# A change to a kernel

A Trainium2 kernel in Tile. Each change is traced through the code before it is run; then its result is given, and at the end why.

## The inputs

From the reference program:

~~~python
D_MODEL = 1024
BATCH = 1
SEQ = 256
DEPTH = 2
N_A_LAYERS = DEPTH // 2
N_B_LAYERS = DEPTH - N_A_LAYERS
POOL_WINDOWS = (2, 4, 8, 16)
N_POOL_GROUPS = len(POOL_WINDOWS)
POOL_GROUP = D_MODEL // N_POOL_GROUPS
HEAD_DIM = 64
N_HEADS = D_MODEL // HEAD_DIM
MOBA_BLOCK = 256
MOBA_TOPK = 3
Q_BLOCK = 128
NUM_BUCKETS = 32
MAX_DISTANCE = 128
D_FF = -(-8 * D_MODEL // (3 * 256)) * 256
EPS = 1e-6
DEPTH_2 = 1
CTX_LEN = 256
GRID_W = 64
HG_HEADS = 4
HG_DK = 128
HG_DV = 128
HG_KEY_WIDTH = HG_HEADS * HG_DK
HG_WIDTH = HG_HEADS * HG_DV
HG_CHUNK = 16
CM_CHUNK = 128
CM_GROUPS = 4
CM_WIDTH = 512
CM_GROUP_DIM = CM_WIDTH // CM_GROUPS
ROWS_PER_CHUNK = CM_CHUNK // GRID_W
SPLIT_IDX = (HG_KEY_WIDTH, 2 * HG_KEY_WIDTH, 3 * HG_KEY_WIDTH, 3 * HG_KEY_WIDTH + HG_WIDTH,
             3 * HG_KEY_WIDTH + 2 * HG_WIDTH, 3 * HG_KEY_WIDTH + 2 * HG_WIDTH + 2 * CM_WIDTH)
D_IN = 3 * HG_KEY_WIDTH + 2 * HG_WIDTH + 2 * CM_WIDTH + 2 * D_MODEL
N_EXPERTS = 64
TOP_K = 8
def setup_inputs(seed=0):
    out = dict(first_inputs(seed))
    for name, value in second_inputs(seed + 1).items():
        if name != "x":
            out[name + "_2"] = value
    return out
def setup_inputs(seed=0):
    import zlib
    import numpy as np
    out = dict(_drawn_inputs(seed))
    spreads = {}
    factors = {'ctx_2': 4.952,
     'c_ctx_2': 5.013,
     'g_post_ffn_2': 4.032,
     'lb_logits_2': 6.733,
     'g_hgrn_out_2': 2.775,
     'cm_ln_b_2': 5.651}
    for name, (base, spread) in spreads.items():
        noise = np.random.default_rng([zlib.crc32(name.encode()), seed]).standard_normal(out[name].shape)
        drawn = base * np.exp(spread * noise) if base else spread * noise
        out[name] = jnp.asarray(drawn.astype(out[name].dtype))
    for name, factor in factors.items():
        out[name] = (out[name] * factor).astype(out[name].dtype)
    return out
~~~

## The kernel

This version passes the check below. Parts that the changes do not touch are left out, as marked.

~~~python
from contextlib import ExitStack
import numpy as np
import concourse.bass as bass
import concourse.tile as tile
from concourse import mybir
from concourse.bass import ds
F32 = mybir.dt.float32
F32R = mybir.dt.float32r
BF = mybir.dt.bfloat16
I32 = mybir.dt.int32
AF = mybir.ActivationFunctionType
ALU = mybir.AluOpType
AX = mybir.AxisListType
ET = mybir.EngineType
PSUM = bass.MemoryType.PSUM
DRAM = bass.MemoryType.DRAM
D = 1024
T = 256
NF = 22
TAIL = 2
EPS = 1e-6
BIG = 1.0e30
N_EX = 64
CAP = 64
NLIST = 32
NEX = 11
NEX2 = 8
NFIX = 8
UNITS = "FFFFSSMHMSMMHMSMMHMSMMMHSMMM"
ROOM = {"F": (2, 64), "H": (1, 128), "M": (2, 64), "S": (4, 32)}
NUNIT = len(UNITS)
def column_plan():
    count = {k: UNITS.count(k) * ROOM[k][0] for k in "HMS"}
    assert sum(count.values()) == N_EX - NFIX and 2 * UNITS[:NFIX // 2].count("F") == NFIX
    at = {"H": 0, "M": count["H"], "S": count["H"] + count["M"]}
    cols, first = [], []
    for k in UNITS[NFIX // 2:]:
        first.append(len(cols))
        for _ in range(ROOM[k][0]):
            cols.extend((at[k], s) for s in range(0, ROOM[k][1], 64))
            at[k] += 1
    return cols, first, count["H"], count["H"] + count["M"]
COLS, FIRST_COL, RANK_M, RANK_S = column_plan()
NCOL = len(COLS)
CTX_UNITS = [(n, b) for n in ("cff", "cfb", "chi") for b in range(4)]
CTX_0 = 7
CTX_AT = list(range(CTX_0, CTX_0 + 8))
def weight_plan():
    plan = []
    def ffn(l):
        for fb in range(NF):
            plan.extend([("gate", l, fb), ("up", l, fb)])
            if 0 <= fb - 1 < NF - TAIL:
                plan.append(("down", l, fb - 1))
            if l == 1 and fb in CTX_AT:
                plan.append(CTX_UNITS[CTX_AT.index(fb)])
        plan.extend(("down", l, f) for f in range(NF - TAIL, NF))
    ffn(0)
    for n in ("k", "v", "q", "o"):
        plan.extend((n, b) for b in range(8))
    ffn(1)
    plan.extend(CTX_UNITS[len(CTX_AT):])
    for n, k in (("ff", 4), ("fb", 4), ("hq", 4), ("hi", 4), ("cv", 4), ("cu", 4), ("hg", 4), ("ga", 8), ("gb", 8)):
        plan.extend((n, b) for b in range(k))
    for b in range(4):
        plan.extend([("wa", b), ("wb", b)])
    plan.extend(("out", b) for b in range(8))
    return plan
PLAN = weight_plan()
GB_LOADS = (0, 0, 1, 1, 1, 3, 2, 2)
MERGE_LOADS = (2, 3, 3, 3, 4, 4, 4, 5)
OUT_LOADS = (5, 5, 6, 6)
GU_AT = (4, 1, 1, 6)
POOL_FILLS, O_FILLS = ((), ((0, 0),), ((0, 1),)), ((), ((9, 0), (9, 1)), ())
F0_FILLS = (((6, 0), (6, 1)), ((7, 0), (7, 1)), ())
F0_SPLITS = (None, None, 0)
POOL_SPLITS = (0, None, 1)
O_SPLITS = (None, None, 0)
O_TAIL = 2
AH2 = 1
FIRST = (3, 3)
DOWN_AHEAD = (0, 1)
LAST_AHEAD = (0, 2)
HALF_FIRST = (2, 0)
NWARM, PM_ACT = 6, 2
MC_AT, LN_AT = (1, 3)
ADA_AT = ((10, (2, 2, 4)), (8, (12, 13, 15)), (11, (16, 17, 18)))
# ... lines 88 to 94 stand in the diff
        self.nland, self.nsplit, self.ahead, self.dahead = nland, nsplit, ahead, dahead
        self.nd = self.ns = self.nu = 0
        self.landed, self.split, self.lo = {}, {}, None
    def loads(self, upto):
        while self.nd <= min(upto, len(PLAN) - 1):
            t = self.pool.tile([128, 1024], F32, tag="land", bufs=self.nland, name="wland")
            self.K.nc.sync.dma_start(out=t, in_=self.src[self.nd])
            self.landed[self.nd] = t
            self.nd += 1
    def splits(self, upto):
        nc = self.K.nc
        while self.ns <= min(upto, len(PLAN) - 1):
            self.loads(self.ns + self.dahead)
            t = self.landed.pop(self.ns)
            h = self.pool.tile([128, 1024], F32R, tag="hi", bufs=self.nsplit, name="whi")
            l = self.pool.tile([128, 1024], F32R, tag="lo", bufs=self.nsplit, name="wlo")
            nc.scalar.copy(h, t)
            late = self.ns - PLAN.index(("ff", 0))
            eng = self.lo or (nc.vector if late < 0 or LO_PARTS[late] == "v" else nc.gpsimd)
            eng.tensor_tensor(l, t, h, op=ALU.subtract)
            self.split[self.ns] = (h, l)
            self.ns += 1
    def get(self, spec, ahead=None):
        assert PLAN[self.nu] == spec, (PLAN[self.nu], spec)
        self.splits(self.nu + (self.ahead if ahead is None else ahead))
        r = self.split.pop(self.nu)
        self.nu += 1
        return r
class Kern:
    def __init__(self, tc, A, dbg=None):
        self.tc, self.nc, self.A, self.dbg = tc, tc.nc, A, dbg
    def dump(self, name, ap):
        if self.dbg is not None and name in self.dbg:
            self.nc.sync.dma_start(out=self.A["dbg_" + name], in_=ap)
    def psw(self, shape=(128, 512)):
        return self.ps.tile(list(shape), F32, tag="w", bufs=2, name="pw")
    def pst(self, shape=(128, 512)):
        return self.ps.tile(list(shape), F32, tag="t", bufs=2, name="pt")
    def psa(self, shape=(128, 512)):
        return self.ps.tile(list(shape), F32, tag="acc", bufs=4, name="pa")
    def small(self, shape, tag, bufs, dt=F32):
        return self.per.tile(list(shape), dt, tag=tag, bufs=bufs, name=tag)
    def row(self, src, at, n, queue=None):
        t = self.per.tile([128, n], F32, tag="grow", bufs=3, name="row")
        (queue or self.nc.gpsimd).dma_start(out=t, in_=bass.AP(tensor=src.tensor, offset=src.offset + at, ap=[[0, 128], [1, n]]))
        return t
    def hT(self):
        t = self.per.tile([128, 2, 8, 256], F32R, tag="h16", name="hT")
        return t[:, 0], t[:, 1]
    def warm(self, func):
        self.nc.scalar.activation(self.small([128, 1], "warm", 2), self.eps, func)
    def square(self, src, ss):
        junk = self.small([128, 512], "junk", 1, BF)
        self.nc.scalar.activation(junk, src, AF.Square, accum_out=ss)
    def squares(self, src, ss):
        for h in range(2):
            self.square(src[h] if isinstance(src, list) else src[:, 512 * h:512 * h + 512], ss[:, h:h + 1])
    def new_ss(self):
        return [self.small([128, 2], "ss", 8) for _ in range(2)]
    def share(self, ss, n):
        self.nc.vector.tensor_scalar(ss[:, 0:1], ss[:, 0:1], 1.0 / n, EPS, op0=ALU.mult, op1=ALU.add)
    def rstd(self, ss, n, shared=False):
        if not shared:
            self.share(ss, n)
        return self.root(ss[:, 1:2], ss[:, 0:1], n)
    def root(self, v, b, n):
        nc = self.nc
        r = self.small([128, 1], "r", 8)
# ... lines 163 to 170 stand in the diff
            P.tensor_tensor(t, y, y, op=ALU.mult)
            P.tensor_tensor(t, t, v, op=ALU.mult)
            P.tensor_scalar(t, t, -0.5, 1.5, op0=ALU.mult, op1=ALU.add)
            P.tensor_tensor(y, y, t, op=ALU.mult)
    def scaled(self, src, r, g, h, sh=None, eng=None):
        nc = self.nc
        sl = slice(512 * h, 512 * h + 512)
        hx = self.small([128, 512], "hx", 3)
        nc.vector.scalar_tensor_tensor(hx, src[:, sl], r, g[:, sl], op0=ALU.mult, op1=ALU.mult)
        if sh is not None:
            (eng or nc.vector).tensor_tensor(hx, hx, sh[:, sl], op=ALU.add)
        return hx
    def t4(self, hx, c, h, dst):
        self.t4_parts(self.t4_flip(hx), c, h, dst)
    def t4_flip(self, hx, psum=None):
        pt = (psum or self.pst)([128, 4, 128])
        for k in range(4):
            self.nc.tensor.transpose(pt[:, k, :], hx[:, 128 * k:128 * k + 128], self.ident)
        return pt
    def t4_parts(self, pt, c, h, dst):
        hi, lo = dst
        o = (slice(None), slice(4 * h, 4 * h + 4), slice(128 * c, 128 * c + 128))
        self.nc.scalar.copy(hi[o], pt)
        self.nc.vector.tensor_tensor(lo[o], pt, hi[o], op=ALU.subtract)
    def fm(self, out, w, act, nk=8, off=0):
        wh, wl = w
        ah, al = act
        for p, (a, b) in enumerate(((wh, ah), (wl, ah), (wh, al))):
            for k in range(nk):
                o = off + 128 * k
                self.nc.tensor.matmul(out, a[:, o:o + 128], b[:, k, :], start=(p == 0 and k == 0),
                                      stop=(p == 2 and k == nk - 1))
    def tm(self, out, act, k, c, w, lo, n, first, last):
        wh, wl = w
        ah, al = act
        cs = slice(128 * c, 128 * c + 128)
        for p, (a, b) in enumerate(((ah, wh), (ah, wl), (al, wh))):
            self.nc.tensor.matmul(out, a[:, k, cs], b[:, lo:lo + n], start=(first and p == 0), stop=(last and p == 2))
    def rows_product(self, nm, act, n_units, tail=TAIL):
        acc = [[self.psa() for _ in range(2)] for _ in range(2)]
        head, at, ws = n_units - tail, [0], {}
        def step():
            b = at[0]
            if b < head:
                w = self.ws.get((nm, b))
                for c in range(2):
                    for nb in range(2):
                        self.tm(acc[c][nb], act, b, c, w, 512 * nb, 512, b == 0, False)
                at[0] += 1
            return b < head
        def rest(c, nb):
            for b in range(head, n_units):
                if b not in ws:
                    ws[b] = self.ws.get((nm, b), n_units - b)
            for b, w in ws.items():
                self.tm(acc[c][nb], act, b, c, w, 512 * nb, 512, False, b == n_units - 1)
            return acc[c][nb]
        return step, rest
    def boundary(self, rest, res, sums, root, half, hT, fills, ahead=1):
        self.ws.lo = self.nc.gpsimd
        hx, pt, late = {}, {}, []
        def flip(c, h):
            pt[c, h] = self.t4_flip(hx[c, h], self.psa if c else None)
        def parts(c, h):
            self.t4_parts(pt[c, h], c, h, hT)
        for nb in range(2):
            res(0, nb, rest(0, nb))
            sums(0, nb)
        acc = [rest(1, nb) for nb in range(2)]
        res(1, 0, acc[0])
        if ahead > 1:
            self.ws.splits(self.ws.nu + ahead - AH2)
        r = root(0)
        sums(1, 0)
        m = HALF_FIRST[len(fills[1])]
        for h in range(m):
            hx[0, h] = half(0, h, r)
        res(1, 1, acc[1])
        sums(1, 1)
        self.ws.splits(self.ws.nu + ahead)
# ... lines 251 to 267 left out
        self.ws.lo = None
        self.late = [lambda r=r: self.ada_post(*r) for r in late if r is not None]
    def boundary_early(self, rest, res, sums, root, half, hT, fills, splits):
        hx, pt = {}, {}
        def ahead(i):
            if splits[i] is not None:
                self.ws.splits(self.ws.nu + splits[i])
# ... lines 275 to 277 left out
        self.ws.lo = self.nc.gpsimd
# ... lines 279 to 309 left out
        self.ws.lo = None
# ... lines 311 to 332 left out
            self.per = per = ctx.enter_context(tc.tile_pool(name="per", bufs=1))
# ... lines 334 to 347 left out
                wp = ws_ctx.enter_context(tc.tile_pool(name="wp", bufs=1, side="left"))
# ... lines 349 to 379 left out
        at = 32 * (nb % 2)
# ... lines 381 to 413 left out
        at = {0: 1, 1: 0, 2: 4, 3: 5, 4: 6, 5: 7}[kind]
# ... lines 415 to 531 left out
    def ffn(self, l, inside):
# ... lines 533 to 536 left out
        for fb in range(NF):
# ... lines 538 to 540 left out
            if fb == NF - 1:
                self.ws.splits(self.ws.nu + LAST_AHEAD[l])
# ... lines 543 to 555 left out
        self.ws.lo = self.nc.gpsimd
        ws = [self.ws.get(("down", l, f), NF - f + DOWN_AHEAD[l]) for f in range(NF - TAIL, NF)]
# ... lines 558 to 600 left out
        slots = [0, 1, 3, 4, 7, 10, 13, 14, 16, 17, 18, 19, 20, 21]
# ... lines 602 to 728 left out
        self.ws.lo = nc.gpsimd
# ... lines 730 to 750 left out
    def second_ffn(self, p):
# ... lines 752 to 759 left out
        vv = [p.tile([128, 512], F32, tag="cv%d" % c, name="cv") for c in range(2)]
# ... lines 761 to 778 left out
        cs, cv = self.new_ss(), self.small([128, 3, 2], "cv", 1)
        def stats(c):
            self.squares(cx[:, c, :], cs[c])
            nc.vector.tensor_tensor(cv[:, 0, c:c + 1], cs[c][:, 0:1], cs[c][:, 1:2], op=ALU.add)
        def roots():
            nc.vector.tensor_scalar(cv[:, 0], cv[:, 0], 1.0 / 1024, EPS, op0=ALU.mult, op1=ALU.add)
            self.newton_rsqrt(cv[:, 0], cv[:, 1], cv[:, 2])
            cr.update((c, cv[:, 1, c:c + 1]) for c in range(2))
# ... lines 787 to 793 left out
        def unit(i, ahead=None):
            nm, b = CTX_UNITS[i]
# ... lines 796 to 798 left out
            w = self.ws.get((nm, b), ahead)
# ... lines 800 to 812 left out
        for nb, at in ADA_AT:
# ... lines 814 to 865 left out
        def root(c):
            V = nc.vector
            self.share(ss[c], 1024)
            t = self.small([128, 1], "r", 8)
            V.tensor_scalar(t, ss[c][:, 1:2], 1.0 / 1024, ss[c][:, 0:1], op0=ALU.mult, op1=ALU.add)
            V.tensor_scalar(t, t, EPS, None, op0=ALU.mult)
            V.scalar_tensor_tensor(t, sf[c][:, 0:1], 1.0 / 1024, t, op0=ALU.mult, op1=ALU.add)
# ... lines 873 to 877 left out
        self.boundary(rest, res, sums, root, lambda c, h, r: self.scaled(x[:, c, :], r, G1, h, sh1), self.hin, (
            [lambda: unit(first, 1), lambda: unit(first + 1, 0)],
            [lambda: unit(first + 2, 1)],
            [lambda: unit(first + 3, 0), lambda: self.ws.splits(self.ws.nu + 1)], [states]), 3)
# ... lines 882 to 884 left out
        self.dump("Sctx", self.S)
    def tile8(self, shape, dt=F32):
        return self.ep.tile(list(shape), dt, tag="ex", bufs=NEX, name="ex")
    def tile_ex(self):
        n = self.nex % (NEX + NEX2)
        self.nex += 1
        if n >= NEX:
            return self.ep2.tile([128, 2048], F32, tag="ex2", bufs=NEX2, name="ex2")
        return self.tile8([128, 2048])
    def mixer(self):
        nc, A = self.nc, self.A
        hT = self.hin
        mc = self.tile8([128, 2048])
        cs = mc[:, 0:1280].rearrange("p (a b) -> p a b", a=10)
        wst = mc[:, 1280:1792].rearrange("p (a b) -> p a b", a=4)
        gout = mc[:, 1792:1920]
        lb = self.tile8([128, 2, 2, 512])
        self.load_lb(lb)
        ln, bst = self.small([128, 1024], "grow", 3), self.small([128, 512], "grow", 3)
        lng, lnb = ln[:, 0:512], ln[:, 512:1024]
        def constants(nm, b):
            if b == MC_AT:
                nc.sync.dma_start(out=mc[:, 0:1920], in_=A["mcst"])
            if b == LN_AT:
                for t, src in ((lng, A["cm_ln_g"]), (lnb, A["cm_ln_b"]), (bst, A["bspat"])):
                    nc.sync.dma_start(out=t, in_=bass.AP(tensor=src.tensor, offset=src.offset, ap=[[0, 128], [1, 512]]))
        post_row = lambda i: self.row(self.rows, 1024 * i, 1024)
        def tmproj(nm, each=lambda nm, b: None):
            zs = [self.psa() for _ in range(2)]
            for b in range(4):
                w = self.ws.get((nm, b))
                for c in range(2):
                    for j in range(2):
                        self.tm(zs[c], hT, 2 * b + j, c, w, 512 * j, 512, b == 0 and j == 0, b == 3 and j == 1)
                each(nm, b)
            return zs
        kf = {}
        kft = [self.tile8([128, 2, 2, 512]) for _ in range(2)]
        def logs(d):
            for c in range(2):
                nc.scalar.activation(kf[d, c][1], kf[d, c][1], AF.Ln)
        for d, nm in enumerate(("ff", "fb")):
            zs = tmproj(nm, constants if d == 0 else lambda nm, b: None)
            self.later()
            for c in range(2):
                kf[d, c] = self.gates(zs[c], lb, d, kft[d][:, c])
            if d == 1:
                logs(0)
                logs(1)
        self.dump("kf", kf[0, 0][0])
        self.dump("lff", kf[0, 0][1])
        qv = self.tile8([128, 2, 1024])
        qT, vt = qv[:, 0].rearrange("p (h t) -> p h t", h=4), qv[:, 1].rearrange("p (c n) -> p c n", c=2)
        sgg = self.tile8([128, 2, 512])
        for b in range(4):
            ps = self.psa([128, 256])
            self.fm(ps, self.ws.get(("hq", b)), hT)
            self.silu2(qT[:, b, :], ps)
        vu = self.tile8([128, 2, 1024])
        vln, uT = vu[:, 0].rearrange("p (c n) -> p c n", c=2), vu[:, 1].rearrange("p (h t) -> p h t", h=4)
        def branches():
            po = yield from self.hgrn(kf, qT, vt, cs)
            bmT = self.tile8([128, 2, 4, 256], F32R)
            for c in range(2):
                ps = self.pst([128, 4, 128])
                for g in range(4):
                    nc.tensor.matmul(ps[:, g, :], vln[:, c, 128 * g:128 * g + 128], wst[:, g, :], start=True, stop=True)
                sl = slice(128 * c, 128 * c + 128)
                b32 = self.scratch().rearrange("p (g t) -> p g t", g=4)
                nc.vector.tensor_tensor(b32, ps, bst.rearrange("p (g t) -> p g t", g=4), op=ALU.add)
                nc.vector.scalar_tensor_tensor(b32, uT[:, :, sl], 0.25, b32, op0=ALU.mult, op1=ALU.mult)
                nc.scalar.copy(bmT[:, 0, :, sl], b32)
                nc.gpsimd.tensor_tensor(bmT[:, 1, :, sl], b32, bmT[:, 0, :, sl], op=ALU.subtract)
                yield
            aT = self.tile8([128, 2, 4, 256], F32R)
            aT = (aT[:, 0], aT[:, 1])
            sq = self.tile8([128, 2, 4, 128])
            v8 = self.small([128, 3, 8], "v8", 1)
            for c in range(2):
                o = po[c].rearrange("p (h d) -> p h d", h=4)
# ... lines 965 to 971 stand in the diff
            a = sq.rearrange("p c h d -> p c (h d)")
            for c in range(2):
                o = po[c].rearrange("p (h d) -> p h d", h=4)
                nc.vector.tensor_tensor(sq[:, c], o, v8[:, 1, 4 * c:4 * c + 4, None].to_broadcast([128, 4, 128]),
                                        op=ALU.mult)
                nc.vector.tensor_tensor(a[:, c], a[:, c], sgg[:, c, :], op=ALU.mult)
                yield
                self.t4(a[:, c], c, 0, aT)
            self.dump("a0", a[:, 0])
            return (bmT[:, 0], bmT[:, 1]), aT
        side = branches()
        state = {}
        def step():
            if "done" not in state:
                try:
                    next(side)
# ... lines 988 to 993 stand in the diff
        zs = tmproj("hi", steps)
        for c in range(2):
            nc.scalar.copy(vt[:, c, :], zs[c])
        zv = tmproj("cv", steps)
        st = self.small([128, 2, 6], "bn", 1)
        mv = self.small([128, 2, 2], "mv", 1)
        rr = self.small([128, 2, 2], "rr", 1)
        def gate_values(i):
            if i < 2:
                self.gelu2(zv[i], vln[:, i, :])
                nc.vector.bn_stats(st[:, i, :], vln[:, i, :])
                nc.vector.bn_aggr(mv[:, i, :], st[:, i, :])
            if i == 2:
                nc.vector.tensor_scalar(mv[:, :, 1], mv[:, :, 1], 0.25, EPS, op0=ALU.mult, op1=ALU.add)
                self.newton_rsqrt(mv[:, :, 1], rr[:, 0, :], rr[:, 1, :])
            if i == 3:
                nc.vector.tensor_scalar(rr[:, 0, :], rr[:, 0, :], 0.5, None, op0=ALU.mult)
            if 3 <= i < 5:
# ... lines 1012 to 1026 stand in the diff
            self.silu2(sgg[:, c, :], zs[c])
            v4 = sgg[:, c, :].rearrange("p (h d) -> p h d", h=4)
            nc.gpsimd.tensor_tensor(v4, v4, gout[:, None, :].to_broadcast([128, 4, 128]), op=ALU.mult)
        sig = {}
        for nm in ("ga", "gb"):
            sig[nm] = self.tile8([128, 8, 256])
            if nm == "gb":
                self.ex, self.nload, self.nex = {}, 0, 4
                self.yg = self.tile8([128, 2, 1024])
                self.wsh = [self.tile8([128, 2048]) for _ in range(3)]
            for b in range(8):
# ... lines 1038 to 1043 stand in the diff
                        G2 = post_row(6)
                    self.loads(GB_LOADS[b])
        while "done" not in state:
            step()
        bmT, aT = state["done"]
        self.post_rows = GP1, sh2, G2
        self.yT = yT = self.hT()
        for b in range(8):
            self.loads(MERGE_LOADS[b])
            if b % 2 == 0:
                wa, wb = self.ws.get(("wa", b // 2)), self.ws.get(("wb", b // 2))
            off = 512 * (b % 2)
            ps = self.psa() if b in (1, 3, 5) else self.psw()
            self.fm(ps[:, 256:512], wb, bmT, 4, off)
            self.fm(ps[:, 0:256], wa, aT, 4, off)
            yy = self.scratch().rearrange("p (a t) -> p a t", a=2)
            y1, y2 = yy[:, 0], yy[:, 1]
            nc.vector.scalar_tensor_tensor(y2, sig["gb"][:, b, :], 1.0, ps[:, 256:512], op0=ALU.add, op1=ALU.mult)
            nc.vector.scalar_tensor_tensor(y1, sig["ga"][:, b, :], 1.0, ps[:, 0:256], op0=ALU.add, op1=ALU.mult)
            nc.vector.tensor_tensor(y1, y1, y2, op=ALU.add)
            nc.scalar.copy(yT[0][:, b, :], y1)
            nc.gpsimd.tensor_tensor(yT[1][:, b, :], y1, yT[0][:, b, :], op=ALU.subtract)
    def scratch(self):
        return self.small([128, 512], "hx", 3)
    def silu2(self, dst, z):
        self.nc.scalar.activation(dst, z, AF.Tanh, scale=0.5)
        self.nc.vector.scalar_tensor_tensor(dst, dst, 1.0, z, op0=ALU.add, op1=ALU.mult)
    def gelu2(self, z, dst=None):
        nc = self.nc
        t = self.scratch()[:, 0:z.shape[-1]]
        dst = t if dst is None else dst
        nc.scalar.activation(t, z, AF.Square)
        nc.vector.tensor_scalar(t, t, 0.044715, 1.0, op0=ALU.mult, op1=ALU.add)
        nc.vector.tensor_tensor(t, t, z, op=ALU.mult)
        nc.scalar.activation(t, t, AF.Tanh, scale=0.7978845608028654)
        nc.vector.scalar_tensor_tensor(dst, t, 1.0, z, op0=ALU.add, op1=ALU.mult)
        return dst
    def hgrn(self, kf, qT, vt, cs):
        nc = self.nc
        po, first = None, [True, True]
        kq = []
        for _ in range(2):
            t = self.tile8([128, 2, 4, 256])
            nc.gpsimd.memset(t, 0.0)
            kq.append((t[:, 0], t[:, 1]))
        bk = self.tile8([128, 2, 4, 256])
        b, kT = bk[:, 0], bk[:, 1]
        at = self.tile8([128, 2, 4, 256])
        turn = [0]
        flat = lambda t: t.rearrange("p h t -> p (h t)")
        blk = lambda t, L: flat(t).rearrange("p (m l) -> p m l", l=L)
        def pair():
            turn[0] += 1
            return kq[turn[0] % 2]
        for d in range(2):
            u16 = cs[:, d, :]
            masks = [cs[:, 2 + 4 * d + i, :] for i in range(4)]
            src, tgt = (0, 1) if d == 0 else (1, 0)
            for c in range(2):
                sl = slice(128 * c, 128 * c + 128)
                ps = self.pst([128, 4, 128])
                for h in range(4):
                    nc.tensor.matmul(ps[:, h, :], kf[d, c][1][:, 128 * h:128 * h + 128], u16, start=True, stop=True)
                nc.scalar.copy(b[:, :, sl], ps)
                ps = self.pst([128, 4, 128])
# ... lines 1109 to 1114 stand in the diff
                K, Q = pair()
                nc.vector.tensor_tensor(blk(Q, 16), blk(b, 16), blk(b, 16)[:, :, mid:mid + 1].to_broadcast([128, 64, 16]),
                                        op=ALU.subtract)
                nc.scalar.activation(K, Q, AF.Exp, scale=-1.0)
                nc.scalar.activation(Q, Q, AF.Exp)
                nc.vector.tensor_tensor(K, kT, K, op=ALU.mult)
                nc.vector.tensor_tensor(Q, qT, Q, op=ALU.mult)
                return K, Q
            def level(L):
                v = lambda t: flat(t).rearrange("p (m two l) -> p m two l", two=2, l=L)
                M = 512 // L
                lst = L - 1 if d == 0 else 0
                tot = v(b)[:, :, src, lst:lst + 1].to_broadcast([128, M, L])
                K, Q = pair()
                Ks, Qt = v(K)[:, :, src, :], v(Q)[:, :, tgt, :]
                nc.vector.tensor_tensor(Ks, tot, v(b)[:, :, src, :], op=ALU.subtract)
                nc.scalar.activation(Qt, v(b)[:, :, tgt, :], AF.Exp)
                nc.scalar.activation(Ks, Ks, AF.Exp)
                nc.vector.tensor_tensor(v(b)[:, :, tgt, :], v(b)[:, :, tgt, :], tot, op=ALU.add)
                nc.vector.tensor_tensor(Qt, v(qT)[:, :, tgt, :], Qt, op=ALU.mult)
                nc.vector.tensor_tensor(Ks, v(kT)[:, :, src, :], Ks, op=ALU.mult)
                return K, Q
            def prod(KQ, m):
                K, Q = KQ
                for c in range(2):
                    sl = slice(128 * c, 128 * c + 128)
                    ps = self.pst([128, 4, 128])
                    for h in range(4):
                        nc.tensor.matmul(ps[:, h, :], K[:, h, sl], Q[:, h, sl], start=True, stop=True)
                    nc.vector.copy_predicated(at[:, c, :, sl],
                                              m[:, None, :].to_broadcast([128, 4, 128]).bitcast(I32), ps)
            def across(KQ):
                K, Q = KQ
                ps = self.pst([128, 4, 128])
                ss, tt = slice(128 * src, 128 * src + 128), slice(128 * tgt, 128 * tgt + 128)
                for h in range(4):
                    nc.tensor.matmul(ps[:, h, :], K[:, h, ss], Q[:, h, tt], start=True, stop=True)
                nc.scalar.copy(at[:, src, :, tt], ps)
            prev = near()
            yield
            for i, L in enumerate((16, 32, 64, 128)):
                cur = level(L)
                yield
                prod(prev, masks[i])
                prev = cur
            e1 = pair()[1]
            nc.scalar.activation(e1, b, AF.Exp)
            nc.vector.tensor_tensor(e1, qT, e1, op=ALU.mult)
            yield
            across(prev)
            yield
            if po is None:
                po = [self.psa() for _ in range(2)]
            for c in range(2):
                sl = slice(128 * c, 128 * c + 128)
                for h in range(4):
                    hs = slice(128 * h, 128 * h + 128)
                    terms = [(at[:, c, h, sl], vt[:, c, hs]), (e1[:, h, sl], self.S[:, d, h, :])]
                    if c == tgt:
                        terms.append((at[:, src, h, sl], vt[:, src, hs]))
                    for j, (l, r) in enumerate(terms):
                        nc.tensor.matmul(po[c][:, hs], l, r, start=first[c],
                                         stop=(d == 1 and h == 3 and j == len(terms) - 1), skip_group_check=True)
                        first[c] = False
            yield
        return po
    def post(self, ctx, ws_ctx):
        nc, x = self.nc, self.x
        V = nc.vector
        GP1, sh2, G2 = self.post_rows
        ss, sx = self.new_ss(), self.new_ss()
        step, rest = self.rows_product("out", self.yT, 8, 4)
        yg = self.yg
        for n in OUT_LOADS:
            step()
            self.loads(n)
        while step():
            pass
        self.warm(AF.Sqrt)
        self.h2 = h2 = self.per.tile([128, 2, 2, 1024], F32R, tag="h16", name="h2")
# ... lines 1195 to 1204 left out
        self.at = self.small([128, 128], "lower", 1)
# ... lines 1206 to 1208 left out
        def gain(c, nb, acc):
            V.tensor_tensor(yg[:, c, hs[nb]], acc, GP1[:, hs[nb]], op=ALU.mult)
        def resid(c, h, r, eng):
            sl = hs[h]
            V.scalar_tensor_tensor(x[:, c, sl], yg[:, c, sl], r, x[:, c, sl], op0=ALU.mult, op1=ALU.add)
            eng.tensor_tensor(yg[:, c, sl], x[:, c, sl], G2[:, sl], op=ALU.mult)
        def sqx(c, h):
            self.square(x[:, c, hs[h]], sx[c][:, h:h + 1])
        def second(c, h, r):
            sl = hs[h]
            V.scalar_tensor_tensor(yg[:, c, sl], yg[:, c, sl], r, sh2[:, sl], op0=ALU.mult, op1=ALU.add)
# ... lines 1220 to 1229 left out
        def copies(c, *eng):
            for h in range(2):
                o = h2T[:, 4 * h:4 * h + 4, 128 * c:128 * c + 128]
                eng[h](o, pts[c, h])
# ... lines 1234 to 1240 left out
        for h in range(2):
            resid(0, h, r, (nc.gpsimd, V)[h])
# ... lines 1243 to 1269 left out
        copies(1, nc.scalar.copy, V.tensor_copy)
# ... lines 1271 to 1319 left out
        ws = self.small([128, 2, 2, 64], "sc", 1)
        W, slot = ws[:, 0], ws[:, 1]
# ... lines 1322 to 1330 left out
        self.W, self.slot, self.M = W, slot, M
# ... lines 1332 to 1334 left out
    def shared_products(self):
        self.gu = []
        for c in range(2):
            self.gu.append(self.psw())
            for k in range(8):
                self.nc.tensor.matmul(self.gu[c], self.h2T[:, k, 128 * c:128 * c + 128],
                                      self.wsh[k // 4][:, 512 * (k % 4):512 * (k % 4) + 512], start=(k == 0), stop=(k == 7))
                yield
    def shared_expert(self):
# ... lines 1344 to 1351 left out
        yield
# ... lines 1353 to 1364 left out
        yield
    def placement(self):
        nc, M, ei = self.nc, self.M, self.ei
        V = nc.vector
# ... lines 1369 to 1379 left out
        V.scalar_tensor_tensor(keys, pc[:, 0:n], float(N_EX), self.iota[0:64, 0:n], op0=ALU.mult, op1=ALU.subtract)
        V.scalar_tensor_tensor(key, pc[:, n:n + 1], float(N_EX), key0, op0=ALU.mult, op1=ALU.add)
        V.tensor_scalar(keys, keys, key, None, op0=ALU.is_gt)
        V.reduce_sum(rank, keys, axis=AX.X)
        V.tensor_copy(cnt, pc[:, n:n + 1])
        oe, ob = t(NCOL), t(NCOL)
        V.tensor_scalar(oe, ranks, rank, None, op0=ALU.is_equal)
        V.tensor_tensor(ob, oe, bases, op=ALU.mult)
        yield
# ... lines 1389 to 1391 left out
        V.tensor_copy(self.plan, pe)
        room, less = t(1), t(1)
        V.tensor_scalar(room, rank, RANK_M - 0.5, -64.0, op0=ALU.is_lt, op1=ALU.mult)
        V.tensor_scalar(less, rank, RANK_S - 0.5, 32.0, op0=ALU.is_gt, op1=ALU.mult)
        V.tensor_tensor(less, less, given, op=ALU.mult)
        V.scalar_tensor_tensor(room, room, -64.0, less, op0=ALU.add, op1=ALU.add)
        V.tensor_tensor(cnt, cnt, room, op=ALU.add)
        self.val = self.small([64, 8], "val", 1)
        V.tensor_scalar(self.val[:, 0:4], self.iota[0:64, 0:4], float(CAP), cnt, op0=ALU.mult, op1=ALU.is_lt)
        V.tensor_scalar(room, room, 1000.0, None, op0=ALU.add)
        V.tensor_scalar(self.val[:, 4:8], self.iota[0:64, 0:4], -float(CAP), room, op0=ALU.mult, op1=ALU.add)
        yield
        self.slotp = self.small([128, 2, NCOL], "slotp", 1)
        self.Wp = self.small([128, 2, NCOL], "Wp", 1)
        yield from self.columns(oe, ob, 0.0, self.slotp, self.Wp, tmp.tile([64, 2, 128]))
    def columns(self, oe, ob, off, slots, W, tt):
        nc = self.nc
        for src, dst in ((self.slot, slots), (self.W, W)):
# ... lines 1410 to 1413 left out
            yield
# ... lines 1415 to 1423 left out
            yield
    def overflow(self):
# ... lines 1426 to 1430 left out
        yield
# ... lines 1432 to 1439 left out
        yield
# ... lines 1441 to 1456 left out
        yield from self.columns(oe, ob, -1000.0, self.slotx, self.Wx, t("tt", (64, 2, 128)))
    def load_unit(self, n):
# ... lines 1459 to 1464 left out
        yield from self.load_experts(idx, self.ex[n])
    def load_experts(self, idx, ws):
        src = self.A["ex"]
        for i in range(3):
            for e, x in enumerate(idx):
# ... lines 1470 to 1473 left out
                yield 1
# ... lines 1475 to 1477 left out
    def tiles(self):
        for i in range(3):
            self.nc.sync.dma_start(out=self.wsh[i], in_=self.A["exs"][:, 2048 * i:2048 * i + 2048])
            yield 1
        for n in range(NUNIT):
            yield from self.load_unit(n)
# ... lines 1484 to 1490 left out
    def experts(self):
        tc, nc, A, per = self.tc, self.nc, self.A, self.per
# ... lines 1493 to 1524 left out
        def front(ws, xg, j, inside={}):
# ... lines 1526 to 1538 left out
        def back(ws, act, ow, j, scatter=lambda c, nb: None):
# ... lines 1540 to 1590 left out
        def sides():
            yield from self.placement()
            yield from self.overflow()
# ... lines 1594 to 1653 left out
        self.t, self.at = t, 0
# ... lines 1655 to 1664 left out
def _prepare(I):
# ... lines 1666 to 1673 left out
    cols = {"hq": 0, "ff": 512, "fb": 1024, "hi": 1536, "hg": 2048, "cu": 2560, "cv": 3072, "ga": 3584, "gb": 4608}
    sgu, sdn = I["w_shared_gu_2"][0], I["w_shared_down_2"][0]
    def unit(s):
# ... lines 1677 to 1693 left out
        if k in ("ff", "fb", "hi", "cv", "hg"):
            return tmblk(w_in[:, cols[k]:cols[k] + 512], s[1])
        if k in ("hq", "cu"):
            return fmblk(w_in[:, cols[k]:cols[k] + 512], s[1])
        if k in ("ga", "gb"):
# ... lines 1699 to 1751 left out
    same = lambda L: (ar[:, None] // L) == (ar[None, :] // L)
# ... lines 1753 to 1768 left out
    at = np.zeros((128, 128), f32)
# ... lines 1770 to 1785 left out
~~~

## The check

Each version is built for the chip and then run in the instruction-level simulator with its race detector on. The run must end, and the outputs must be finite and agree with the reference within bounds. A version can fail by a data race, a semaphore race, a deadlock, NaN or inf, wrong values, a read of memory that it has not written, or a refusal by the build. The simulator fills memory that was never written with NaN and refuses most reads of bytes that still belong to an earlier tile. Tile gives a tile its slot at its first write; tiles of one tag take their slots in the order in which the code first writes them, while other ready work may be reordered; a deadlock over slots is found when the kernel is built.

## Change 1, to the kernel above

~~~diff
--- before.py
+++ after.py
@@ -88,7 +88,9 @@
 LO_PARTS = "vvvvvvvvvvvvvvvgvgvgvgvgvgvgvgvgvgvgvgvgvgvgvgvgvgvgvvvvvvvv"
 LOG_AT = (15, 16, 17)
 CTX_STEPS = (0, 1, 1, 2, 3, 3, 4, 5, 5, 6)
-STEPS = {'hi': (0, 1, 0, 1), 'cv': (1, 1, 1, 0), 'cu': (1, 0, 1, 1), 'hg': (1, 0, 1, 0), 'ga': (1, 1, 1, 1, 1, 1, 1, 1), 'gb': (1, 1, 1, 1, 1, 1, 1, 1)}
+STEPS = {'hi': (0, 1, 0, 1), 'cv': (1, 1, 1, 0), 'cu': (1, 0, 1, 1), 'hg': (1, 1, 0, 1), 'ga': (0, 1, 1, 1, 1, 1, 1, 1), 'gb': (1, 1, 1, 0, 1, 1, 1, 1)}
+SPLIT_FIRST = (("cu", 3), ("hg", 0), ("hg", 1))
+NORM_AT = {1: 2, 4: 3, 5: 4}
 class Stream:
     def __init__(self, K, src, pool, nland, nsplit, ahead, dahead):
         self.K, self.src, self.pool = K, src, pool
@@ -163,8 +165,8 @@
         nc.scalar.activation(r, v, AF.Sqrt, scale=1.0 / n, bias=b)
         nc.vector.reciprocal(r, r)
         return r
-    def newton_rsqrt(self, v, y, t):
-        V, P = self.nc.vector, self.nc.gpsimd
+    def newton_rsqrt(self, v, y, t, eng=None):
+        V, P = self.nc.vector, eng or self.nc.gpsimd
         V.tensor_scalar(t.bitcast(I32), v.bitcast(I32), 1, None, op0=ALU.logical_shift_right)
         V.tensor_scalar(y.bitcast(I32), t.bitcast(I32), -1, 0x5F3759DF, op0=ALU.mult, op1=ALU.add)
         for _ in range(3):
@@ -965,7 +967,7 @@
                 nc.scalar.activation(sq[:, c], o, AF.Square)
                 nc.vector.reduce_sum(v8[:, 0, 4 * c:4 * c + 4], sq[:, c], axis=AX.X)
             nc.vector.tensor_scalar(v8[:, 0, :], v8[:, 0, :], 1.0 / 128, EPS, op0=ALU.mult, op1=ALU.add)
-            self.newton_rsqrt(v8[:, 0, :], v8[:, 1, :], v8[:, 2, :])
+            self.newton_rsqrt(v8[:, 0, :], v8[:, 1, :], v8[:, 2, :], nc.vector)
             yield
             yield
             nc.vector.tensor_scalar(v8[:, 1, :], v8[:, 1, :], 0.25, None, op0=ALU.mult)
@@ -988,6 +990,8 @@
                 except StopIteration as e:
                     state["done"] = e.value
         def steps(nm, b):
+            if (nm, b) in SPLIT_FIRST:
+                self.ws.splits(self.ws.nu + 2)
             for _ in range(STEPS[nm][b]):
                 step()
         step()
@@ -1012,15 +1016,15 @@
                 c = i - 3
                 v = vln[:, c, :]
                 nc.vector.tensor_scalar(v, v, mv[:, c, 0:1], rr[:, 0, c:c + 1], op0=ALU.subtract, op1=ALU.mult)
-                nc.gpsimd.tensor_tensor(v, v, lng, op=ALU.mult)
-                nc.gpsimd.tensor_tensor(v, v, lnb, op=ALU.add)
+                nc.vector.tensor_tensor(v, v, lng, op=ALU.mult)
+                nc.vector.tensor_tensor(v, v, lnb, op=ALU.add)
         for b in range(4):
             ps = self.psw([128, 256])
             self.fm(ps, self.ws.get(("cu", b)), hT)
             self.gelu2(ps, uT[:, b, :])
-            gate_values(b)
+            if b < 2:
+                gate_values(b)
             steps("cu", b)
-        gate_values(4)
         GP1, sh2 = post_row(4), post_row(5)
         zs = tmproj("hg", steps)
         for c in range(2):
@@ -1038,6 +1042,8 @@
                 ps = self.psw([128, 256])
                 self.fm(ps, self.ws.get((nm, b)), hT)
                 nc.scalar.activation(sig[nm][:, b, :], ps, AF.Tanh, scale=0.5)
+                if nm == "ga" and b in NORM_AT:
+                    gate_values(NORM_AT[b])
                 steps(nm, b)
                 if nm == "gb":
                     if b == 0:
@@ -1109,6 +1115,8 @@
                 for h in range(4):
                     nc.tensor.transpose(ps[:, h, :], kf[d, c][0][:, 128 * h:128 * h + 128], self.ident)
                 nc.scalar.copy(kT[:, :, sl], ps)
+                if c < d:
+                    yield
             nc.gpsimd.memset(at, 0.0)
             mid = (7, 8)[d]
             def near():
~~~

### Trace

1. The diff, in order.
 - Constants: `STEPS` changes for 'hg', 'ga' and 'gb'; `SPLIT_FIRST` and `NORM_AT` are new.
 - `newton_rsqrt` gains `eng`, the engine of its later arithmetic; the `v8` call passes `nc.vector`.
 - `steps` may call `self.ws.splits(self.ws.nu + 2)`, touching tags "land", "hi" and "lo".
 - `gate_values`: the gain and bias on `vln` move from gpsimd to vector, reading `lng` and `lnb` (tag "grow").
 - The cu loop calls `gate_values` only for b = 0, 1. The call with 4 before `post_row(4)` is gone. Calls 2, 3, 4 move to ga b = 1, 4, 5.
 - `hgrn` gains a yield for c < d, between the halves that fill `b` and `kT`.

2. Yields of `branches`, by hand. In `hgrn` with d=0: near 1, levels 2 to 5, e1 6, across 7, po 8. With d=1 the new yield at c=0 is 9; near is 10, levels 11 to 14, e1 15, across 16, po 17. bmT c=0 runs in call 18 and c=1 in call 19. Then newton 20, the bare yield 21, a c=0 22, t4 of c=0 with a c=1 23, and return in call 24.

3. Calls by unit. The lone `step()` is call 1. 'hi' makes 2 and 3, 'cv' 4 to 6. 'cu' makes 7 (b=0), 8 (b=2), 9 (b=3). 'hg' makes 10 (b=0), 11 (b=1), 12 (b=3). 'ga' makes 13 (b=1), 14, 15, 16 (b=4), 17 (b=5), 18 (b=6), 19 (b=7). 'gb' makes 20, 21, 22 (b=0..2), none at b=3, 23 (b=4), 24 (b=5). `while "done" not in state` covers any remainder.

4. Does bmT read `vln` before it is normalised? `gate_values(0)` and (1) write raw `vln` and `mv` at cu b=0, 1. (2) makes `rr` at ga b=1, (3) halves `rr` and normalises c=0 at b=4, (4) normalises c=1 at b=5. The first reader is call 18 at ga b=6. `rr` is halved once, before both uses. Order holds. `vt` is written after 'hi' (call 3) and first read in call 8. `uT` is complete after cu b=3. `sgg` is written after 'hg' and read in call 22.

5. Does the new yield let anything overwrite `b` or `kT`? Call 9 writes the c=0 halves for d=1; the last d=0 reader of `b` is e1 in call 6, and `kT` was last read in level 128, call 5. `at` was read for d=0 in call 8 and `nc.gpsimd.memset(at, 0.0)` falls in call 10, before prod in call 12. Code between calls 9 and 10 (the `post_row` DMAs, ws splits, tm) uses none of them, and near() reads both halves after the c loop. `pst` tiles are filled and copied inside one call each, so nothing is held over the yield.

6. PSUM tag "acc", 4 buffers. hi `zs` 2 and `zv` 2 fill it; the vt copies free the first pair. `gate_values(0)` and (1) still read `zv` at cu b=0, 1 through `gelu2`. `po` takes 2 in call 8, hg `zs` the other 2, freed by `silu2`. `po` lives until call 22. The merge requests acc only after call 24. No more than four are needed. The moved gate calls read no PSUM.

7. Tag "ex", 11 buffers. Order of first writes: mc, lb, kft 2, qv, kq 2, bk, at, vu, sgg make 11. Then ga takes one freed by lb, bmT (call 18) one freed by kft, whose last reader is now call 10. gb follows, then sq in call 20. By then kq 2, bk, at, qv are done after call 17, and mc and vu after call 19. Live: sgg, ga, gb, bmT, sq. aT's first write is call 23 at gb b=4, formerly at b=2 ahead of `self.loads(1)`; now the b=2 and b=3 loads precede it. The body of `loads` is left out; `tiles()` yields one per shared tile, so `self.loads(1)` reads as a count of one, wsh[0]. Then wsh[0], aT make 7 live of 11. Even all three wsh tiles make 9.

8. Tag "grow", 3 buffers: `ln`, `bst`, then GP1, sh2, G2. Formerly `ln` had its last reader, `gate_values(4)`, before `post_row(4)`. Now GP1 takes the third buffer and sh2's DMA, written in the code before 'hg', needs `ln`'s buffer, last read at ga b=5. Is that a cycle? If gpsimd stopped at the sh2 DMA it would be one: `gate_values(2)` still uses gpsimd in `newton_rsqrt`, and some "lo" parts of ga weights are gpsimd too. But the slot is given at the first write, and ready work may be placed ahead of a write with no slot. The DMA is then not ready while the newton work, the lo parts and the vector normalisation are. None has a data dependence on sh2; its reader `second` is in `post`. `ln`'s release depends only on its accessors: the DMAs and gate 3 and 4. Once gate 4 is placed, sh2 is placed. G2 follows by taking `bst`, last read in call 19 at ga b=7, before gb b=0. The ordering rule inside the tag (ln, bst, GP1, sh2, G2) asks for nothing else, so no slot cycle arises.

9. Can sh2's DMA land over `lng` while vector reads it? The write to the reused slot is held by the release of `ln`, which covers the vector reads, and Tile places that semaphore. Closed.

10. `SPLIT_FIRST`. At (cu,3) `nu` is hg 0, so splits reach hg 2; at (hg,0) hg 3; at (hg,1) ga 0. Three weights are held ahead. The `boundary` call already passes 3 and splits to `nu + 3`, four weights, on the same stream. `each(nm, b)` and `steps("cu", b)` run after the matmuls of the current weight. `ns` only advances, so no weight is split twice; `get` later finds `ns` beyond and pops. The lo engine is chosen by index, not time.

11. Operands. The v8 newton on vector is fp32 SBUF `tensor_tensor` and `tensor_scalar`, as is `vln` times `lng`; all are SBUF tiles over 128 partitions, so quadrants match. The Trainium skill's page on VectorE warns that its drain does not make a same-engine read-after-write safe; Tile supplies those waits, since every access is to tracked tiles. The arithmetic is the same formula, with no value changed beyond engine.

12. The forecast: the riskiest new access is the sh2 row waiting on `ln`'s buffer, closed by ready work passing the waiting write and by no reader of `ln` depending on sh2. If the queue were fixed in code order it would deadlock at build, which is the remaining risk. All other moved reads follow their writers, so the version should pass.

Verdict before the run: it passes the check (chance of passing: 82 in 100).

### Result

The version deadlocked.

~~~text
DeadlockException: Deadlock detected!
Tile row_7007 (needed by I-7008, InstDMACopy from kernel.py::141) is waiting for a slot of tag 'grow' of pool 'per' (bufs=3); all of that tag's slots are held by grow_6215, grow_6216, row_7005.
Tile wland_7059 (needed by I-7060, InstDMACopy from kernel.py::103) is waiting for a slot of tag 'land' of pool 'wp' (bufs=5); all of that tag's slots are held by wland_6847, wland_6892, wland_6951, wland_6987, wland_7023.
If the tiles on a line above must be live at the same time, raise bufs= for their tag or give some of them another tag.
  line 1790, in kernel: with tile.TileContext(nc) as tc:
~~~

## Trying a fix

The message has `sh2` (`row_7007`) waiting for tag 'grow', whose three slots hold `ln` (`grow_6215`), `bst` (`grow_6216`) and `GP1` (`row_7005`). Its line on tag 'land' gives `wland_7059` waiting behind five landed weights. `post_row(5)` stands before the 'hg' loop and issues its DMA from gpsimd. Moving `gate_values` 2 to 4 into 'ga' put the last reads of `ln` later, at b = 5. Behind the stalled DMA stand gpsimd lo parts ('hg' 3 is index 27 of `LO_PARTS`, a g) and the Newton steps of `gate_values(2)`. Unsplit weights keep their 'land' slots, and 'ga' is never reached; that `wland_6847` is 'hg' 3 is only likely. This repair requests `sh2` after `gate_values(4)`. Moving only that request keeps the new schedule; another queue would merely stall elsewhere.

~~~diff
--- before.py
+++ after.py
@@ -1026,5 +1026,5 @@
                 gate_values(b)
             steps("cu", b)
-        GP1, sh2 = post_row(4), post_row(5)
+        GP1 = post_row(4)
         zs = tmproj("hg", steps)
         for c in range(2):
@@ -1045,4 +1045,6 @@
                 if nm == "ga" and b in NORM_AT:
                     gate_values(NORM_AT[b])
+                    if b == 5:
+                        sh2 = post_row(5)
                 steps(nm, b)
                 if nm == "gb":
~~~

Every use of `ln` now precedes the DMA of `sh2` in the code, so its slot can be released without work behind that DMA. `GP1` still takes the third slot, and `G2` follows `sh2` after call 19 has last read `bst`. No buffer is added. The remaining risk is a second slot cycle hidden so far in tag 'ex' or the weight tags, whose left-out parts cannot be counted; the printed counts fit. Chance of passing: 87 in 100.

The patched version passed the check.

The pass confirms that requesting `sh2` after `gate_values(4)` cures the fault; the patched version was not run on a chip. It does not show which instructions stood behind the waiting DMA, and "another queue would merely stall elsewhere" was not tested. The patch keeps all of the change and gives up only the early load of `sh2`. `GP1` could move with it, but need not, since its slot was free.

## Why change 1 failed

Tiles of one tag are first written in code order, so a reused slot is safe when its last reader, and the work that reader needs, stands before the new first write. Reordering of ready work does not pass a DMA that waits on the same engine if the queue is fixed in code order. Before the change `gate_values(4)` stood ahead of both rows, so the last reads of `ln` preceded `sh2` in the code.

On a chip. The build stops while the instructions are being ordered, so no program exists and nothing reaches a chip.

The trace in hindsight. Step 8 found the place and named the cycle, then closed it wrongly. It rested on "ready work may be placed ahead of a write with no slot", and concluded "no slot cycle arises". The statement that ready work may be reordered does not promise that all later gpsimd work passes a DMA without a slot, and the result does not bear out that promise. Step 8 named the gpsimd lo parts but did not follow them to the tag 'land', the message's second line. Step 12 repeats the error where it calls the sh2 row "closed by ready work passing the waiting write"; the risk it then names, a deadlock at build, is the one that came. The patched version needs no such passing for the `sh2` row.

Step 6 has a smaller slip: "`po` lives until call 22". The c=1 product reads `po[1]` in call 23, as it does `sgg`. The merge takes 'acc' only after call 24, so nothing follows from it. Step 7 lists `mc` before `lb`, but `load_lb(lb)` stands in the code before the DMA into `mc`, so `lb` is most likely written first; the body of `load_lb` is left out, and the count of 11 is the same either way.

To carry over. When a change moves the last reader of a tile later, check whether another tile of the same tag that needs this tile's slot, with no other slot free, is first written before that reader in the code. Check also whether the reader, or work it needs, stands behind that first write on its queue. If both hold and the queue is fixed in code order, expect a deadlock and do not count on reordering to break it. `GP1` is also written before the last reader of `ln`, but it had a slot of its own.
